# Conformer depthwise convolution split between VectorE and TensorE, with the layernorm statistics moved one side step earlier

A Trainium2 kernel in raw Bass, reviewed for correctness before it was run.

## The reference

~~~python
import math
import jax, jax.numpy as jnp
from jax import lax
import numpy as np
D_MODEL = 1024
BATCH = 1
SEQ = 256
DEPTH = 2
CHUNK = 64
N_META = 16
BLOCK_Q = 128
MIX_WIDTH = D_MODEL
A_HEADS = 8
A_HEAD_DIM = (MIX_WIDTH // 2) // A_HEADS
A_WIDTH = A_HEADS * A_HEAD_DIM
B_GROUPS = 8
B_WIDTH = MIX_WIDTH // 2
B_CONV = 3
AB_IN = 3 * A_WIDTH + 3 * B_WIDTH
CF_INNER = D_MODEL
CF_CONV = 31
PEER_HEADS = 8
PEER_KEY_DIM = 256
PEER_HALF = PEER_KEY_DIM // 2
N_KEYS = 128
N_EXPERTS = N_KEYS * N_KEYS
PEER_TOPK = 16
PEER_BLOCK = 128
N_EVEN = (DEPTH + 1) // 2
N_ODD = DEPTH // 2
EPS = 1e-6
kernel_name = "hybrid_stickbreak_shortconv_conformer_peer"
def rmsnorm(x, g):
    xf = x.astype(jnp.float32)
    y = xf * lax.rsqrt(jnp.mean(xf * xf, axis=-1, keepdims=True) + EPS) * g.astype(jnp.float32)
    return y.astype(x.dtype)
def layernorm(x, g, b):
    xf = x.astype(jnp.float32)
    mu = jnp.mean(xf, axis=-1, keepdims=True)
    var = jnp.mean(jnp.square(xf - mu), axis=-1, keepdims=True)
    y = (xf - mu) * lax.rsqrt(var + EPS) * g.astype(jnp.float32) + b.astype(jnp.float32)
    return y.astype(x.dtype)
def causal_depthwise_conv(x, w):
    K, C = w.shape
    return lax.conv_general_dilated(
        x, w[:, None, :].astype(x.dtype), window_strides=(1,), padding=[(K - 1, 0)],
        dimension_numbers=('NWC', 'WIO', 'NWC'), feature_group_count=C)
def stick_breaking_attention(q, k, v):
    B, H, L, dh = q.shape
    nb = L // BLOCK_Q
    qb = q.reshape(B, H, nb, BLOCK_Q, dh).transpose(2, 0, 1, 3, 4)
    key_pos = jnp.arange(L)
    scale = 1.0 / math.sqrt(dh)
    def block(args):
        q_blk, start = args
        z = jnp.einsum('bhqd,bhkd->bhqk', q_blk, k).astype(jnp.float32) * scale
        q_pos = start + jnp.arange(BLOCK_Q)
        mask = key_pos[None, :] < q_pos[:, None]
        log_beta = jax.nn.log_sigmoid(z)
        log_not = jnp.where(mask, jax.nn.log_sigmoid(-z), 0.0)
        log_w = log_beta + lax.cumsum(log_not, axis=3, reverse=True) - log_not
        w = jnp.where(mask, jnp.exp(log_w), 0.0)
        return jnp.einsum('bhqk,bhkd->bhqd', w.astype(v.dtype), v)
    out = lax.map(block, (qb, jnp.arange(nb, dtype=jnp.int32) * BLOCK_Q))
    return out.transpose(1, 2, 0, 3, 4).reshape(B, H, L, dh)
def mixer_ab(y, w_in, conv_w, w_out):
    B, L, _ = y.shape
    proj = y @ w_in
    q, k, v, gate_b, gate_c, h = jnp.split(proj, 6, axis=-1)
    to_heads = lambda t: t.reshape(B, L, A_HEADS, A_HEAD_DIM).transpose(0, 2, 1, 3)
    a_out = stick_breaking_attention(to_heads(q), to_heads(k), to_heads(v))
    a_out = a_out.transpose(0, 2, 1, 3).reshape(B, L, A_WIDTH)
    b_out = gate_b * causal_depthwise_conv(gate_c * h, conv_w)
    return jnp.concatenate([a_out, b_out], axis=-1) @ w_out
def mixer_conformer(y, w_pw1, b_pw1, conv_w, conv_b, ln_g, ln_b, w_pw2, b_pw2):
    z = y @ w_pw1 + b_pw1
    a, g = jnp.split(z, 2, axis=-1)
    z = a * jax.nn.sigmoid(g)
    z = causal_depthwise_conv(z, conv_w) + conv_b
    z = jax.nn.silu(layernorm(z, ln_g, ln_b))
    return z @ w_pw2 + b_pw2
def peer(y, w_q, sub_keys, u, v):
    B, L, D = y.shape
    T = B * L
    yt = y.reshape(T, D)
    q = (yt @ w_q).reshape(T, PEER_HEADS, 2, PEER_HALF)
    s = jnp.einsum('thpc,pnc->thpn', q, sub_keys).astype(jnp.float32)
    val, idx = lax.top_k(s, PEER_TOPK)
    cand = val[:, :, 0, :, None] + val[:, :, 1, None, :]
    cand_idx = idx[:, :, 0, :, None] * N_KEYS + idx[:, :, 1, None, :]
    top_val, top_pos = lax.top_k(cand.reshape(T, PEER_HEADS, PEER_TOPK * PEER_TOPK), PEER_TOPK)
    expert = jnp.take_along_axis(cand_idx.reshape(T, PEER_HEADS, -1), top_pos, axis=-1)
    gate = jax.nn.softmax(top_val, axis=-1).astype(y.dtype)
    nb = T // PEER_BLOCK
    def block(args):
        xb, eb, gb = args
        ub = jnp.take(u, eb, axis=0)
        act = gb * jax.nn.gelu(jnp.einsum('thkd,td->thk', ub, xb), approximate=False)
        vb = jnp.take(v, eb, axis=0)
        return jnp.einsum('thk,thkd->td', act, vb)
    out = lax.map(block, (yt.reshape(nb, PEER_BLOCK, D),
                          expert.reshape(nb, PEER_BLOCK, PEER_HEADS, PEER_TOPK),
                          gate.reshape(nb, PEER_BLOCK, PEER_HEADS, PEER_TOPK)))
    return out.reshape(B, L, D)
def setup_inputs(seed: int = 0) -> dict:
    key = jax.random.key(seed)
    ks = jax.random.split(key, 20)
    n = lambda k, shape, s: jax.random.normal(k, shape, jnp.float32) * s
    D = D_MODEL
    return {
        "x": n(ks[0], (BATCH, SEQ, D), 1.0),
        "meta_tokens": n(ks[1], (N_META, D), 1.0),
        "mix_norm_g": 1.0 + n(ks[2], (DEPTH, D), 0.02),
        "ffn_norm_g": 1.0 + n(ks[3], (DEPTH, D), 0.02),
        "final_norm_g": 1.0 + n(ks[4], (D,), 0.02),
        "ab_w_in": n(ks[5], (N_EVEN, D, AB_IN), D ** -0.5),
        "ab_conv_w": n(ks[6], (N_EVEN, B_CONV, B_WIDTH), B_CONV ** -0.5),
        "ab_w_out": n(ks[7], (N_EVEN, MIX_WIDTH, D), MIX_WIDTH ** -0.5),
        "cf_w_pw1": n(ks[8], (N_ODD, D, 2 * CF_INNER), D ** -0.5),
        "cf_b_pw1": n(ks[9], (N_ODD, 2 * CF_INNER), 0.02),
        "cf_conv_w": n(ks[10], (N_ODD, CF_CONV, CF_INNER), CF_CONV ** -0.5),
        "cf_conv_b": n(ks[11], (N_ODD, CF_INNER), 0.02),
        "cf_ln_g": 1.0 + n(ks[12], (N_ODD, CF_INNER), 0.02),
        "cf_ln_b": n(ks[13], (N_ODD, CF_INNER), 0.02),
        "cf_w_pw2": n(ks[14], (N_ODD, CF_INNER, D), CF_INNER ** -0.5),
        "cf_b_pw2": n(ks[15], (N_ODD, D), 0.02),
        "peer_w_q": n(ks[16], (DEPTH, D, PEER_HEADS * PEER_KEY_DIM), D ** -0.5),
        "peer_sub_keys": n(ks[17], (DEPTH, 2, N_KEYS, PEER_HALF), PEER_HALF ** -0.5),
        "peer_u": n(ks[18], (DEPTH, N_EXPERTS, D), D ** -0.5),
        "peer_v": n(ks[19], (DEPTH, N_EXPERTS, D), PEER_HEADS ** -0.5),
    }
def reference(x, meta_tokens, mix_norm_g, ffn_norm_g, final_norm_g, ab_w_in, ab_conv_w,
              ab_w_out, cf_w_pw1, cf_b_pw1, cf_conv_w, cf_conv_b, cf_ln_g, cf_ln_b,
              cf_w_pw2, cf_b_pw2, peer_w_q, peer_sub_keys, peer_u, peer_v):
    B, S, D = x.shape
    L = S + N_META
    Lp = -(-L // BLOCK_Q) * BLOCK_Q
    h = jnp.concatenate([
        jnp.broadcast_to(meta_tokens.astype(x.dtype)[None], (B, N_META, D)),
        x,
        jnp.zeros((B, Lp - L, D), x.dtype)], axis=1)
    for i in range(DEPTH):
        y = rmsnorm(h, mix_norm_g[i])
        if i % 2 == 0:
            j = i // 2
            h = h + mixer_ab(y, ab_w_in[j], ab_conv_w[j], ab_w_out[j])
        else:
            j = i // 2
            h = h + mixer_conformer(y, cf_w_pw1[j], cf_b_pw1[j], cf_conv_w[j], cf_conv_b[j],
                                    cf_ln_g[j], cf_ln_b[j], cf_w_pw2[j], cf_b_pw2[j])
        y = rmsnorm(h, ffn_norm_g[i])
        h = h + peer(y, peer_w_q[i], peer_sub_keys[i], peer_u[i], peer_v[i])
    h = rmsnorm(h, final_norm_g)
    return h[:, N_META:N_META + S, :]
_drawn_inputs = setup_inputs
def setup_inputs(seed=0):
    import zlib
    import numpy as np
    out = dict(_drawn_inputs(seed))
    spreads = {}
    factors = {'final_norm_g': 2.882,
     'cf_b_pw1': 3.456,
     'cf_ln_g': 3.454,
     'cf_ln_b': 3.677,
     'cf_b_pw2': 2.72}
    for name, (base, spread) in spreads.items():
        noise = np.random.default_rng([zlib.crc32(name.encode()), seed]).standard_normal(out[name].shape)
        drawn = base * np.exp(spread * noise) if base else spread * noise
        out[name] = __import__('jax').numpy.asarray(drawn.astype(out[name].dtype))
    for name, factor in factors.items():
        out[name] = (out[name] * factor).astype(out[name].dtype)
    return out
~~~

## The kernel before

This version passed the check below.

Parts that the change does not touch are left out, as marked.

~~~python
import concourse.bass as bass
from concourse import mybir
from contextlib import ExitStack
def hybrid_trunk(nc, x, meta_tokens, mix_norm_g, ffn_norm_g, final_norm_g, ab_w_in, ab_conv_w, ab_w_out,
                 cf_w_pw1, cf_b_pw1, cf_conv_w, cf_conv_b, cf_ln_g, cf_ln_b, cf_w_pw2, cf_b_pw2,
                 peer_w_q, peer_sub_keys, peer_u, peer_v, out):
    f32, u32 = mybir.dt.float32, mybir.dt.uint32
    ALU, ACT = mybir.AluOpType, mybir.ActivationFunctionType
    AX = mybir.AxisListType.X
    P = 128
    D = x.shape[2]
    C = D // P
    META = meta_tokens.shape[0]
    SEQ = x.shape[1]
    L = META + SEQ
    TILES = SEQ // P
    AH = 8
    AW = D // 2
    DH = AW // AH
    AC = AW // P
    KC = ab_conv_w.shape[1]
    CK = cf_conv_w.shape[1]
    H = 8
    NK = peer_sub_keys.shape[2]
    NE = peer_u.shape[1]
    TOPK = 16
    GT = P // H
    EPS = 1e-6
    LOW = -3.0e38
    NB = 4
    NU = 8
    KT = [(0, P), (P, P), (2 * P, L - 2 * P)]
    KW = [L - k0 for k0, _ in KT]
    KO = [0, KW[0], KW[0] + KW[1]]
    ZW = sum(KW)
    ctx = ExitStack()
    with ctx:
        def sb(name, shape, dt=f32):
            return ctx.enter_context(nc.sbuf_tensor(name, shape, dt))
        def sem(name):
            return ctx.enter_context(nc.semaphore(name))
# ... lines 42 to 69 left out
        NPAR = 2 * C + 2 * C + KC * AC + 2 * C + 5 * C - C
# ... lines 71 to 104 left out
        BLOCKS = [(0, L - P, META), (L - P, P, L - P)]
        BW = L - P
# ... lines 107 to 127 left out
        Z = carve(AH, ZW)
        A = carve(AH, ZW)
        S = carve(AH, ZW)
        WQ = 4
        wq0 = rowsV.rearrange("p (i k) d -> p i (k d)", i=WQ).rearrange("p i (c n) -> p i c n", c=C)
        ps = ctx.enter_context(nc.psum_tensor("ps", [P, 8, 512], f32))
# ... lines 134 to 151 left out
        assert n == NPAR <= P
        def par(name, i):
            return params[:, prow[name] + i:prow[name] + i + 1]
        keys_dram = peer_sub_keys.rearrange("l s n c -> n (l s) c")
# ... lines 156 to 165 left out
        s_tpe = sem("s_tpe")
        s_sq = sem("s_sq")
        s_ss = sem("s_ss")
        s_rms = sem("s_rms")
        s_y = sem("s_y")
        s_proj = sem("s_proj")
        s_bank = [sem(f"s_bank{b}") for b in range(2)]
        s_vt = sem("s_vt")
        s_vte = sem("s_vte")
        s_z = sem("s_z")
        s_ze = sem("s_ze")
        s_zz = sem("s_zz")
        s_abs = sem("s_abs")
        s_e0 = sem("s_e0")
        s_ln = sem("s_ln")
        s_spl = sem("s_spl")
        s_spm = sem("s_spm")
        s_suf = sem("s_suf")
        s_lw = sem("s_lw")
        s_ew = sem("s_ew")
        s_wm = sem("s_wm")
        s_av = sem("s_av")
        s_ave = sem("s_ave")
        s_b = sem("s_b")
        s_pad = sem("s_pad")
        s_res = sem("s_res")
        s_gz = sem("s_gz")
        s_cv = sem("s_cv")
        s_mu = sem("s_mu")
        s_xc = sem("s_xc")
        s_xn = sem("s_xn")
        s_sz = sem("s_sz")
        s_chain = sem("s_chain")
        s_qg = sem("s_qg")
        s_yg = sem("s_yg")
        s_sc = sem("s_sc")
        s_yr = sem("s_yr")
        s_top = sem("s_top")
        s_exp = sem("s_exp")
        s_idx = sem("s_idx")
        s_idv = sem("s_idv")
        s_u = [sem(f"s_u{k}") for k in range(TOPK)]
        s_v = [sem(f"s_v{k}") for k in range(TOPK)]
        s_dot = sem("s_dot")
        s_gel = sem("s_gel")
        s_m = sem("s_m")
        s_vm = sem("s_vm")
# ... lines 213 to 223 left out
        def hold(eng, name, s, value):
            eng.wait_ge(s, value)
            if not isinstance(value, int):
                eng.sem_inc(s_turn[name], 1)
        w_in, w_out = ab_w_in[0], ab_w_out[0]
        w_pw1, w_pw2 = cf_w_pw1[0], cf_w_pw2[0]
        w_q = [peer_w_q[i] for i in range(2)]
        SEQW = [("in", w_in, 24), ("out", w_out, 8)]
# ... lines 232 to 242 left out
        sums_before = {"in": 1, "out": 1, "q0A": 2, "q0B": 2}
        for i in range(len(BLOCKS)):
            sums_before.update({"pw1%d" % i: 3 + 4 * i, "pw2%d" % i: 5 + 4 * i, "q1%d" % i: 6 + 4 * i})
        def turn(name, k):
            return first[name] + k + 2 * sums_before[name]
        G0, G1 = L // GT, SEQ // GT
        N = G0 + G1
        GB = BLOCKS[1][0] // GT
        SIDE = 8
        assert GB + SIDE == G0 and G0 + SIDE < N - 1
        def token(n, layer):
            return n * GT - layer * (G0 - 1) * GT
        def layer_of(n):
            return int(n >= G0)
        def step(n):
            if isinstance(n, int) and GB <= n < GB + 2 * SIDE:
                return (n - GB) // SIDE, (n - GB) % SIDE
            return 0, None
        def pipeline(eng, body):
            body(0, 0, False, True)
            with eng.Fori(1, GB) as n:
                body(n, 0, True, True)
            for n in range(GB, GB + 2 * SIDE):
                body(n, layer_of(n), True, True)
            with eng.Fori(GB + 2 * SIDE, N - 1) as n:
                body(n, 1, True, True)
            body(N - 1, 1, True, False)
        block = ctx.enter_context(nc.Block())
        @block.sync
        def _(sp):
            for i in range(TILES):
                sp.dma_start(xin[:, i, :], x[0, i * P:(i + 1) * P, :]).then_inc(s_x, 16)
            sp.dma_start(min_[0:META, :], meta_tokens).then_inc(s_x, 16)
            def chunk(w, b, col):
                return sp.dma_start(wring[:, b, :, :], w.rearrange("(c p) n -> p c n", p=P)[:, :, col]).then_inc(s_w[b], 16)
            for name, w, k in SEQW:
                if first[name] == 0:
                    for b in range(NB):
                        chunk(w, b, bass.ts(b, P))
                    lo = 1
                else:
                    lo = 0
                with sp.Fori(lo, k // NB) if k // NB - lo > 1 else ExitStack() as r:
                    if k // NB - lo <= 1:
                        r = lo
                    for b in range(NB):
                        sp.wait_ge(s_proj, first[name] + r * NB + b - NB + 1)
                        if name[:3] == "pw1":
                            col = bass.ds(r * (NB // 2 * P) + (b % 2) * D + b // 2 * P, P)
                        else:
# ... lines 293 to 303 left out
        def _(pool):
            nc.gpsimd.memset(ident[:, :], 0.0).then_inc(s_const, 1)
            nc.gpsimd.memset(ones[:, :], 1.0).then_inc(s_const, 1)
            nc.gpsimd.memset(epsc[:, :], EPS).then_inc(s_const, 1)
# ... lines 308 to 312 left out
            nc.gpsimd.affine_select(out=tri[:, :], in_=ones[:, :], compare_op=ALU.is_ge, fill=0.0, base=0,
                                    pattern=[[-1, P]], channel_multiplier=1).then_inc(s_const, 1)
            nc.gpsimd.memset(gz[:, :, 0:CK - 1], 0.0).then_inc(s_pad, 1)
            pool.wait_ge(s_tpe, 8)
            nc.gpsimd.memset(cx[:, :, 0:KC - 1], 0.0).then_inc(s_pad, 1)
            nc.gpsimd.memset(Z[:, :, KO[2]:ZW], 0.0).then_inc(s_zz, 1)
            def mask(t, half, done):
                for (k0, kn), ko in zip(KT, KO):
                    v = t[0:kn, half * (AH // 2):(half + 1) * (AH // 2), ko:ko + kn]
                    nc.gpsimd.affine_select(out=v, in_=v, compare_op=ALU.is_gt, fill=0.0, base=0,
                                            pattern=[[0, AH // 2], [1, kn]], channel_multiplier=-1).then_inc(done, 1)
            for half in range(2):
                pool.wait_ge(s_spl, half + 1)
                mask(S, half, s_spm)
            for half in range(2):
                pool.wait_ge(s_ew, half + 1)
                mask(A, half, s_wm)
            def gathers(n, layer, before, after):
# ... lines 331 to 343 left out
            pool.sem_inc(s_idv, 1)
            pool.wait_ge(s_y, 2)
            with pool.Fori(0, N) as n:
                gathers(n, 0, True, True)
        @block.scalar
        def _(act):
# ... lines 350 to 356 left out
            act.dma_start(kin, keys_dram).then_inc(s_keys, 16)
            act.dma_start(cin[0:CK, :], cf_conv_w[0]).then_inc(s_cw, 16)
            act.dma_start(gfin[:, :], final_norm_g.unsqueeze(0).to_broadcast([GT, D])).then_inc(s_gf, 16)
            for i in range(TILES):
                act.wait_ge(s_tp, 1 + 2 * i)
                act.copy(hT[:, 0:4, META + i * P:META + (i + 1) * P],
                         ps[:, 1 + 2 * i, :].rearrange("p (c t) -> p c t", t=P)).then_inc(s_tpe, 1)
            act.wait_ge(s_tp, 5)
            act.copy(hT[:, :, 0:META], ps[:, 5, 0:C * META].rearrange("p (c t) -> p c t", t=META)).then_inc(s_tpe, 1)
            def free_both(s, value):
                act.wait_ge(s, value)
                act.sem_inc(s_bank[0], 1)
                act.sem_inc(s_bank[1], 1)
            def root(m, w):
                act.wait_ge(s_ss, m)
                act.activation(rstd[:, 0:w], ps[:, 0, 0:w], ACT.Sqrt, bias=epsc[:, :], scale=1.0 / D).then_inc(s_rms, 1)
                free_both(s_rms, m)
            def evacuate(name, count, dst):
                n0 = first[name]
                with act.Fori(0, count // NB) as r:
                    for b in range(NB):
                        hold(act, "act", s_proj, n0 + r * NB + b + 1)
                        act.copy(dst(r, b), ps[:, b % 2, 0:L]).then_inc(s_bank[b % 2], 1)
            act.wait_ge(s_tpe, 5)
            act.activation(sq[:, :, :], hT[:, :, :], ACT.Square).then_inc(s_sq, 1)
            act.wait_ge(s_tp, 6)
            act.copy(params[:, :], ps[:, 1, 0:NPAR]).then_inc(s_tpe, 1)
# ... lines 384 to 386 left out
            act.wait_ge(s_tp, 8)
            act.copy(convT[:, :, :], ps[:, 7, 0:C * CK].rearrange("p (c k) -> p c k", k=CK)).then_inc(s_tpe, 1)
            act.wait_ge(s_tpe, 8)
            evacuate("in", 12, lambda r, b: proj[:, bass.ds(r * NB + b, 1), :].rearrange("p a t -> p (a t)"))
            act.wait_ge(s_zz, 1)
            for h in range(AH):
                act.wait_ge(s_z, h + 1)
                b = 2 + h % 6
                act.activation(Z[:, h, 0:KO[2]], ps[:, b, 0:KO[2]], ACT.Copy, scale=DH ** -0.5).then_inc(s_ze, 1)
                act.activation(Z[0:KT[2][1], h, KO[2]:ZW], ps[0:KT[2][1], b, KO[2]:ZW], ACT.Copy,
                               scale=DH ** -0.5).then_inc(s_ze, 1)
            HH = AH // 2
            for half in range(2):
                a = A[:, half * HH:(half + 1) * HH, :]
                act.wait_ge(s_ze, (half + 1) * AH)
                act.activation(a, Z[:, half * HH:(half + 1) * HH, :], ACT.Abs).then_inc(s_abs, 1)
                act.wait_ge(s_abs, half + 1)
                act.activation(a, a, ACT.Exp, scale=-1.0).then_inc(s_e0, 1)
                act.wait_ge(s_e0, half + 1)
                act.activation(a, a, ACT.Ln, bias=1.0).then_inc(s_ln, 1)
            for half in range(2):
                act.wait_ge(s_lw, (half + 1) * AH)
                act.activation(A[:, half * HH:(half + 1) * HH, :], Z[:, half * HH:(half + 1) * HH, :],
                               ACT.Exp).then_inc(s_ew, 1)
# ... lines 411 to 413 left out
            act.wait_ge(s_res, C)
            act.activation(sq[:, :, :], hT[:, :, :], ACT.Square).then_inc(s_sq, 1)
            root(2, L)
            def queries0(half, lo, hi):
                c0, wi, _ = BLOCKS["AB".index(half)]
                for k in range(lo, hi):
                    act.wait_ge(s_proj, first["q0" + half] + k + 1)
                    act.copy(qT[:, k // 2, k % 2, c0:c0 + wi], ps[:, k % 2, 0:wi]).then_inc(s_bank[k % 2], 1)
            def prepare(n, layer):
                if isinstance(n, int) and n in (0, G0):
                    q = ("q0A", 16) if n == 0 else ("q10", 16)
                    act.wait_ge(s_bank[0], 1 + turn(*q) // 2)
                    act.wait_ge(s_bank[1], 1 + turn(*q) // 2)
                if isinstance(n, int) and n == G0 + SIDE:
                    act.wait_ge(s_bank[0], 1 + turn("q11", 16) // 2)
                    act.wait_ge(s_bank[1], 1 + turn("q11", 16) // 2)
                if isinstance(n, int) and n == 1:
                    act.wait_ge(s_bank[0], 1 + turn("q0B", 16) // 2)
                    act.wait_ge(s_bank[1], 1 + turn("q0B", 16) // 2)
                if not (isinstance(n, int) and n == 0):
                    hold(act, "act", s_sc, n)
                act.copy(qg[:, :, :, :], qT[:, :, :, bass.ds(token(n, layer), GT)].rearrange("p h s t -> p s h t")
                         ).then_inc(s_qg, 1)
                if not (isinstance(n, int) and n == 0):
                    hold(act, "act", s_yr, n)
                act.copy(yg[:, :, :, :], yT[:, :, bass.ds(token(n, layer), GT)].unsqueeze(2)
                         .to_broadcast([P, C, H, GT])).then_inc(s_yg, 1)
            def exps(n):
                hold(act, "act", s_top, n + 1)
                act.activation(gexp[:, :], topv[:, :], ACT.Exp, bias=negm[:, :], accum_out=gsum[:, :]
                               ).then_inc(s_exp, 1)
            def early(n):
                w, j = step(n)
                if j == 1:
                    root(3 + 3 * w, BLOCKS[w][1])
                if j == 5:
                    root(4 + 3 * w, P)
                if j == 6:
                    root(5 + 3 * w, P)
            def beside(n):
                w, j = step(n)
                c0, wi, o0 = BLOCKS[w]
                if j in (1, 2):
                    if j == 2 or w:
                        act.wait_ge(s_gz, 2 * w + j - 1)
                    for c in range(C // 2):
                        act.wait_ge(s_proj, first["pw1%d" % w] + (j - 1) * C + 2 * c + 1)
                        act.activation(ga[:, c, 0:wi], ps[:, 0, 0:wi], ACT.Identity,
                                       bias=par("pw1_b", (j - 1) * (C // 2) + c)).then_inc(s_bank[0], 1)
                        act.wait_ge(s_proj, first["pw1%d" % w] + (j - 1) * C + 2 * c + 2)
                        act.activation(sg[:, c, 0:wi], ps[:, 1, 0:wi], ACT.Sigmoid,
                                       bias=par("pw1_b", C + (j - 1) * (C // 2) + c)).then_inc(s_bank[1], 1)
                if j == 5:
                    act.wait_ge(s_xn, w + 1)
                    for c in range(C):
                        act.activation(cv[:, c, :], cv[:, c, :], ACT.Silu, bias=par("ln_b", c), scale=par("ln_g", c)
                                       ).then_inc(s_sz, 1)
                    for c in range(C):
                        act.wait_ge(s_proj, first["pw2%d" % w] + c + 1)
                        act.activation(sqb[:, c, 0:P], ps[:, c % 2, 0:P], ACT.Identity, bias=par("pw2_b", c)
                                       ).then_inc(s_bank[c % 2], 1)
                if j in (6, 7):
                    for k in range(C):
                        kk = (j - 6) * C + k
                        act.wait_ge(s_proj, first["q1%d" % w] + kk + 1)
                        act.copy(qT[:, kk // 2, kk % 2, o0:o0 + P], ps[:, kk % 2, 0:P]).then_inc(s_bank[kk % 2], 1)
            def late(n):
                w, j = step(n)
                c0, wi, o0 = BLOCKS[w]
                if j == 0:
                    act.wait_ge(s_ha, 1 + n)
                    act.activation(sqb[:, :, 0:wi], hT[:, :, c0:c0 + wi], ACT.Square).then_inc(s_sq, 1)
                if j == 4:
                    act.wait_ge(s_xc, w + 1)
                    act.activation(sqb[:, :, 0:P], cv[:, :, :], ACT.Square).then_inc(s_sq, 1)
                if j == 5:
                    act.wait_ge(s_res, C + 1 + w)
                    act.activation(sqb[:, :, 0:P], hT[:, :, o0:o0 + P], ACT.Square).then_inc(s_sq, 1)
            def evacuate_output(n, layer):
                hold(act, "act", s_vm, 1 + n * TOPK)
                if layer == 0 or (isinstance(n, int) and n == G0 + 1):
                    hold(act, "act", s_ot, n)
                else:
                    hold(act, "act", s_fin, n - G0 - 1)
                act.copy(osb[:, :], po[0:GT, :, :].rearrange("p a b -> p (a b)")).then_inc(s_oe, 1)
            def residual_of(n):
                act.copy(hg[:, :, :], hT[:, :, bass.ds(token(n, 1), GT)]).then_inc(s_hg, 1)
            def root_of_output(n):
                hold(act, "act", s_oe, n)
                act.activation(sqo[:, :], osb[:, :], ACT.Square, accum_out=ssq[:, :]).then_inc(s_ssq, 1)
                hold(act, "act", s_ssq, n - G0)
                act.activation(rsq[:, :], ssq[:, :], ACT.Sqrt, bias=epsc[0:GT, :], scale=1.0 / D).then_inc(s_rsq, 1)
            def store(n):
                hold(act, "act", s_fin, n - 1 - G0)
                act.dma_start(out[0, bass.ds(token(n - 2, 1) - META, GT), :], rowsO[:, :]).then_inc(s_out, 16)
            def body(n, layer, before, after):
                lb = layer_of(n - 1) if isinstance(n, int) else layer
                nl = layer_of(n + 1) if isinstance(n, int) else layer
                last_step = step(n)[1] == SIDE - 1
                if after and not last_step:
                    prepare(n + 1, nl)
# ... lines 515 to 544 left out
        def _(pe):
# ... lines 546 to 556 left out
            last.then_inc(s_tp, 1)
            pe.wait_ge(s_par, 16 * len(loads))
            pe.wait_ge(s_tpe, 5)
            pe.transpose(ps[:, 1, 0:NPAR], pin[0:NPAR, :], ident[0:NPAR, 0:NPAR]).then_inc(s_tp, 1)
            def sums(src, w, s, ready, name):
                pe.wait_ge(*ready)
                t = turn(name, 0) // 2 - (2 if s is s_mu else 1)
                pe.wait_ge(s_bank[0], t + 1)
                for c in range(C):
                    last = pe.matmul(ps[:, 0, 0:w], ones[:, :], src[:, c, 0:w], start=(c == 0), stop=(c == C - 1))
                last.then_inc(s, 1)
            def chunk(name, k, b, rhs, w, r=0):
                pe.wait_ge(s_w[b], (r + (ring[name] + k) // NB) * 16 + 16)
                pe.wait_ge(s_bank[b % 2], r * (NB // 2) + turn(name, k) // 2 + 1)
                for c in range(C):
                    last = pe.matmul(ps[:, b % 2, 0:w], wring[:, b, c, :], rhs(c), start=(c == 0), stop=(c == C - 1))
# ... lines 573 to 585 left out
            last.then_inc(s_tp, 1)
            pe.wait_ge(s_y, 1)
            project("in", 12, lambda c: yT[:, c, :], L)
            pe.wait_ge(s_tpe, 8)
            def gates(lo):
                for k in range(lo, lo + 4):
                    chunk("in", k, k % NB, lambda c: yT[:, c, :], L)
            pe.wait_ge(s_bank[0], 1 + turn("in", 12) // 2)
            pe.wait_ge(s_bank[1], 1 + turn("in", 12) // 2)
            for t, (k0, kn) in enumerate(KT):
                for c in range(AC):
# ... lines 597 to 641 left out
            sums(sq, L, s_ss, (s_sq, 2), "q0A")
            pe.wait_ge(s_y, 2)
            def queries0(half):
                c0, wi, _ = BLOCKS["AB".index(half)]
                for k in range(16):
                    if k % (16 // WQ) == 0:
                        pe.wait_ge(s_wq[k // (16 // WQ)], 16)
                    pe.wait_ge(s_bank[k % 2], turn("q0" + half, k) // 2 + 1)
                    for c in range(C):
                        at = k % (16 // WQ) * P
# ... lines 652 to 663 left out
            def rows(n):
                hold(pe, "pe", s_yg, n + 1)
                hold(pe, "pe", s_dot, NU + n * TOPK)
                for c in range(C):
                    last = pe.transpose(yrep[:, c * P:(c + 1) * P], yg[:, c, :, :].rearrange("p h t -> p (h t)"),
                                        ident[:, :])
                last.then_inc(s_yr, 1)
            def values(n, layer):
# ... lines 672 to 676 left out
                for k in range(TOPK):
                    hold(pe, "pe", s_v[k], 16 * (n + 1))
                    for q in range(2):
                        last = pe.matmul(po[0:GT, q, :], mix[:, k, :], rowsV[:, k, 512 * q:512 * (q + 1)],
                                         start=(k == 0), stop=(k == TOPK - 1))
                    if k == 0 and layer:
                        for c in range(C):
                            q, at = c // 4, c % 4 * P
                            pe.matmul(po[0:GT, q, at:at + P], hg[:, c, :], ident[:, :], start=False, stop=False)
                    last.then_inc(s_vm, 1)
            def back(n):
                hold(pe, "pe", s_oe, n)
                hold(pe, "pe", s_ha, n)
                for c in range(C):
                    last = pe.transpose(pt[:, c, :], osb[:, c * P:(c + 1) * P], ident[0:GT, 0:GT])
                last.then_inc(s_ot, 1)
            def early(n):
                w, j = step(n)
                c0, wi, o0 = BLOCKS[w]
                if j == 1:
                    sums(sqb, wi, s_ss, (s_sq, 3 + 3 * w), "pw1%d" % w)
                if j == 5:
                    sums(sqb, P, s_ss, (s_sq, 4 + 3 * w), "pw2%d" % w)
                if j == 6:
                    sums(sqb, P, s_ss, (s_sq, 5 + 3 * w), "q1%d" % w)
            def beside(n):
                w, j = step(n)
                c0, wi, o0 = BLOCKS[w]
                if j in (1, 2):
                    pe.wait_ge(s_y, 3 + 2 * w)
                    for k in range((j - 1) * C, j * C):
                        chunk("pw1%d" % w, k, k % NB, lambda c: yT[:, c, c0:c0 + wi], wi)
                if j == 4:
                    sums(cv, P, s_mu, (s_cv, C * (w + 1)), "pw2%d" % w)
                if j == 5:
                    pe.wait_ge(s_sz, C * (w + 1))
                    for k in range(C):
                        chunk("pw2%d" % w, k, k % NB, lambda c: cv[:, c, :], P)
                if j in (6, 7):
                    pe.wait_ge(s_y, 4 + 2 * w)
                    for k in range((j - 6) * C, (j - 5) * C):
                        chunk("q1%d" % w, k, k % NB, lambda c: yT[:, c, o0:o0 + P], P)
            def body(n, layer, before, after):
                early(n)
                if before and (layer_of(n - 1) if isinstance(n, int) else layer) == 0:
                    back(n)
                last_step = step(n)[1] == SIDE - 1
                nl = layer_of(n + 1) if isinstance(n, int) else layer
                if after and not last_step:
                    scores(n + 1, nl)
                beside(n)
                if after and last_step:
# ... lines 729 to 737 left out
        def _(dve):
            chain = [0]
            def link(ins):
                chain[0] += 1
                ins.then_inc(s_chain, 1)
                dve.wait_ge(s_chain, chain[0])
            def norm(m, dst, src, gains, w, done):
                dve.wait_ge(s_rms, m)
                link(nc.vector.reciprocal(rstd[:, 0:w], rstd[:, 0:w]))
# ... lines 747 to 762 left out
            HH = AH // 2
            def gates(lo):
                for k in range(lo, lo + 4):
                    dve.wait_ge(s_proj, first["in"] + k + 1)
                    nc.vector.tensor_copy(proj[:, k, :], ps[:, k % 2, 0:L]).then_inc(s_bank[k % 2], 1)
            def softplus(half):
                sl = slice(half * HH, (half + 1) * HH)
                dve.wait_ge(s_ln, half + 1)
                nc.vector.scalar_tensor_tensor(out=S[:, sl, :].rearrange("p a b -> p (a b)"),
                                               in0=Z[:, sl, :].rearrange("p a b -> p (a b)"), scalar=0.0,
                                               in1=A[:, sl, :].rearrange("p a b -> p (a b)"), op0=ALU.max,
                                               op1=ALU.add).then_inc(s_spl, 1)
            def log_weights(half):
                for h in range(half * HH, (half + 1) * HH):
                    dve.wait_ge(s_suf, h + 1)
# ... lines 778 to 780 left out
                    z2 = Z[0:KT[2][1], h, KO[2]:ZW]
                    nc.vector.tensor_tensor(z2, z2, ps[0:KT[2][1], b, KO[2]:ZW], ALU.subtract).then_inc(s_lw, 1)
            gates(12)
            softplus(0)
# ... lines 785 to 787 left out
            gates(20)
            dve.wait_ge(s_pad, 2)
            for b in range(2):
                dve.wait_ge(s_bank[b], 1 + turn("in", 24) // 2)
            link(nc.vector.tensor_tensor(cx[:, :, KC - 1:], proj[:, 4 * AC:5 * AC, :], proj[:, 5 * AC:6 * AC, :], ALU.mult))
            log_weights(1)
# ... lines 794 to 805 left out
            for c in range(AC):
                dve.wait_ge(s_chain, done + c)
                nc.vector.tensor_tensor(mixT[:, AC + c, :], proj[:, 3 * AC + c, :], ct[:, c, :], ALU.mult).then_inc(s_b, 1)
            for c in range(C):
                dve.wait_ge(s_proj, first["out"] + c + 1)
                nc.vector.tensor_tensor(hT[:, c, :], hT[:, c, :], ps[:, c % 2, 0:L], ALU.add).then_inc(s_res, 1)
                dve.wait_ge(s_res, c + 1)
                dve.sem_inc(s_bank[c % 2], 1)
            def route(n, layer):
# ... lines 815 to 833 left out
                nc.vector.max(topv[:, 0:8], c1)
                nc.vector.tensor_scalar(idxf[:, 0, :], idx[:, 0, :], float(NK), None, ALU.mult)
                nc.vector.tensor_scalar(idxf[:, 1, :], idx[:, 1, :], float(layer * NE), None, ALU.add)
                dve.drain()
                nc.vector.max_index(topp[:, 0:8], topv[:, 0:8], c1)
                nc.vector.match_replace(c2, topv[:, 0:8], c1, LOW)
                nc.vector.tensor_scalar(negm[:, :], topv[:, 0:1], -1.0, None, ALU.mult)
                dve.drain()
                nc.vector.max(topv[:, 8:16], c2).then_inc(s_top, 1)
                dve.drain()
                nc.vector.max_index(topp[:, 8:16], topv[:, 8:16], c2)
                dve.drain()
                nc.vector.tensor_scalar(posu[:, 0, :], topp[:, :], 4, None, ALU.logical_shift_right)
                nc.vector.tensor_scalar(posu[:, 1, :], topp[:, :], 15, None, ALU.bitwise_and)
                dve.drain()
                nc.vector.tensor_copy(posf[:, :, :], posu[:, :, :])
                dve.drain()
                for s in range(2):
                    nc.vector.tensor_tensor(hot[:, s, :, :], posf[:, s, :].unsqueeze(2).to_broadcast([P, TOPK, TOPK]),
                                            iota16[:, :].unsqueeze(1).to_broadcast([P, TOPK, TOPK]), ALU.is_equal)
                dve.drain()
                for s in range(2):
                    nc.vector.tensor_tensor(hot[:, s, :, :], hot[:, s, :, :],
                                            idxf[:, s, :].unsqueeze(1).to_broadcast([P, TOPK, TOPK]), ALU.mult)
                dve.drain()
                nc.vector.tensor_reduce(out=picked[:, :, :], in_=hot[:, :, :, :], axis=AX, op=ALU.add)
                dve.drain()
                hold(dve, "dve", s_idv, n + 1)
                nc.vector.tensor_tensor(expU[:, :], picked[:, 0, :], picked[:, 1, :], ALU.add).then_inc(s_idx, 1)
            def convolve(chunks, o0):
                for k in range(CK if chunks else 0):
                    for c in chunks:
                        tap, src = convT[:, c, k:k + 1], gz[:, c, o0 + k:o0 + k + P]
                        if k == 0:
                            ins = nc.vector.tensor_scalar(cv[:, c, :], src, tap, par("cv_b", c), ALU.mult, ALU.add)
                        else:
                            dve.wait_ge(s_chain, chain[0] - len(chunks) + 1)
                            ins = nc.vector.scalar_tensor_tensor(out=cv[:, c, :], in0=src, scalar=tap, in1=cv[:, c, :],
                                                                 op0=ALU.mult, op1=ALU.add)
                        ins.then_inc(s_chain, 1)
                        chain[0] += 1
                if chunks:
                    dve.wait_ge(s_chain, chain[0])
                    dve.sem_inc(s_cv, len(chunks))
            def mid(n):
                w, j = step(n)
                c0, wi, o0 = BLOCKS[w]
                if j == 1:
                    norm(3 + 3 * w, yT[:, :, c0:c0 + wi], hT[:, :, c0:c0 + wi], ("mix_g", C), wi, s_y)
                if j == 4:
                    convolve((7,), o0)
                if j == 5:
                    dve.wait_ge(s_rms, 4 + 3 * w)
                    link(nc.vector.reciprocal(rstd[:, 0:P], rstd[:, 0:P]))
                    nc.vector.tensor_tensor(cv[:, :, :], cv[:, :, :], rstd[:, 0:P].unsqueeze(1).to_broadcast([P, C, P]),
                                            ALU.mult).then_inc(s_xn, 1)
                if j == 6:
                    norm(5 + 3 * w, yT[:, :, o0:o0 + P], hT[:, :, o0:o0 + P], ("ffn_g", C), P, s_y)
            def late(n):
                w, j = step(n)
                c0, wi, o0 = BLOCKS[w]
                if j in (1, 2):
                    for b in range(2):
                        dve.wait_ge(s_bank[b], 1 + turn("pw1%d" % w, j * C) // 2)
                    if j == 1:
                        dve.wait_ge(s_pad, 1)
                    half = slice((j - 1) * (C // 2), j * (C // 2))
                    nc.vector.tensor_tensor(gz[:, half, CK - 1 + c0:CK - 1 + c0 + wi], ga[:, :, 0:wi], sg[:, :, 0:wi],
                                            ALU.mult).then_inc(s_gz, 1)
                    dve.wait_ge(s_gz, 2 * w + j)
                convolve({1: (0, 1), 2: (2, 3, 4), 3: (5, 6)}.get(j, ()), o0)
                if j == 4:
                    dve.wait_ge(s_mu, w + 1)
                    link(nc.vector.tensor_scalar(mu[:, :], ps[:, 0, 0:P], 1.0 / D, None, ALU.mult))
                    dve.sem_inc(s_bank[0], 1)
                    dve.sem_inc(s_bank[1], 1)
                    nc.vector.tensor_tensor(cv[:, :, :], cv[:, :, :], mu[:, :].unsqueeze(1).to_broadcast([P, C, P]),
                                            ALU.subtract).then_inc(s_xc, 1)
                if j == 5:
                    for b in range(2):
                        dve.wait_ge(s_bank[b], 1 + turn("pw2%d" % w, C) // 2)
                    nc.vector.tensor_tensor(hT[:, :, o0:o0 + P], hT[:, :, o0:o0 + P], sqb[:, :, 0:P], ALU.add
                                            ).then_inc(s_res, 1)
            def body(n, layer, before, after):
                hold(dve, "dve", s_yr, n + 1)
                if not isinstance(n, int) or n:
                    hold(dve, "dve", s_gel, n)
                for k in range(TOPK):
                    hold(dve, "dve", s_u[k % NU], n * (16 * TOPK // NU) + 16 * (k // NU + 1))
                    row = rowsU[:, k % NU, :]
                    nc.vector.tensor_tensor_reduce(out=row, in0=row, in1=yrep, scale=1.0, scalar=0.0, op0=ALU.mult,
                                                   op1=ALU.add, accum_out=dots[:, k:k + 1]).then_inc(s_dot, 1)
                    if k == TOPK // 2 - 1:
                        mid(n)
                hold(dve, "dve", s_exp, n + 1)
                nc.vector.reciprocal(grec[:, :], gsum[:, :])
                hold(dve, "dve", s_gel, n + 1)
                dve.drain()
                nc.vector.scalar_tensor_tensor(out=coef[:, :], in0=gel[:, :], scalar=grec[:, :], in1=gexp[:, :],
                                               op0=ALU.mult, op1=ALU.mult)
                hold(dve, "dve", s_vm, 1 + n * TOPK)
                dve.drain()
                nc.vector.tensor_tensor(mix[:, :, :], coef[:, :].unsqueeze(2).to_broadcast([P, TOPK, GT]),
                                        sel[:, :].unsqueeze(1).to_broadcast([P, TOPK, GT]), ALU.mult).then_inc(s_m, 1)
                if after:
                    route(n + 1, layer_of(n + 1) if isinstance(n, int) else layer)
# ... lines 940 to 949 left out
            def finish(n):
# ... lines 951 to 956 left out
                nc.vector.scalar_tensor_tensor(out=rowsO[:, :], in0=osb[:, :], scalar=rsq[:, :], in1=gfin[:, :],
                                               op0=ALU.mult, op1=ALU.mult).then_inc(s_fin, 1)
            norm(2, yT[:, :, :], hT[:, :, :], ("ffn_g", 0), L, s_y)
            dve.wait_ge(s_pdve, 1)
# ... lines 961 to 964 left out
_INS = ['x', 'meta_tokens', 'mix_norm_g', 'ffn_norm_g', 'final_norm_g', 'ab_w_in', 'ab_conv_w', 'ab_w_out', 'cf_w_pw1',
        'cf_b_pw1', 'cf_conv_w', 'cf_conv_b', 'cf_ln_g', 'cf_ln_b', 'cf_w_pw2', 'cf_b_pw2', 'peer_w_q',
        'peer_sub_keys', 'peer_u', 'peer_v']
def kernel(**inputs):
# ... lines 969 to 974 left out
    for name in _INS:
        a = _np.ascontiguousarray(inputs[name])
        arrays[f"in_{name}_dram"] = a
        args.append(nc.dram_tensor(f"in_{name}_dram", a.shape, _mybir.dt.from_np(a.dtype), kind="ExternalInput").ap())
    shape = tuple(inputs["x"].shape)
    args.append(nc.dram_tensor("out_0_dram", shape, _mybir.dt.float32, kind="ExternalOutput").ap())
# ... lines 981 to 984 left out
~~~

## The change

The side work in each eight-step block spent most of VectorE's time on the 31-tap depthwise convolution. The change gives channel chunks 6 and 7 to TensorE, as 31 accumulating matmuls each against diagonal tap matrices that ScalarE builds in an eight-slot ring inside `sqb`. VectorE keeps chunks 0 to 5, two per step. With the convolution complete at step 3, the mean, variance, normalisation and Silu all fit in step 4, so the second pointwise matmul can begin at step 5 without waiting.

~~~diff
--- before.py
+++ after.py
@@ -190,8 +190,10 @@
         s_pad = sem("s_pad")
         s_res = sem("s_res")
         s_gz = sem("s_gz")
         s_cv = sem("s_cv")
+        s_dg = sem("s_dg")
+        s_dgu = sem("s_dgu")
         s_mu = sem("s_mu")
         s_xc = sem("s_xc")
         s_xn = sem("s_xn")
         s_sz = sem("s_sz")
@@ -267,8 +269,9 @@
             with eng.Fori(GB + 2 * SIDE, N - 1) as n:
                 body(n, 1, True, True)
             body(N - 1, 1, True, False)
         block = ctx.enter_context(nc.Block())
+        PECONV = (6, 7)
         @block.sync
         def _(sp):
             for i in range(TILES):
                 sp.dma_start(xin[:, i, :], x[0, i * P:(i + 1) * P, :]).then_inc(s_x, 16)
@@ -445,10 +448,8 @@
             def early(n):
                 w, j = step(n)
                 if j == 1:
                     root(3 + 3 * w, BLOCKS[w][1])
-                if j == 5:
-                    root(4 + 3 * w, P)
                 if j == 6:
                     root(5 + 3 * w, P)
             def beside(n):
                 w, j = step(n)
@@ -462,13 +463,24 @@
                                        bias=par("pw1_b", (j - 1) * (C // 2) + c)).then_inc(s_bank[0], 1)
                         act.wait_ge(s_proj, first["pw1%d" % w] + (j - 1) * C + 2 * c + 2)
                         act.activation(sg[:, c, 0:wi], ps[:, 1, 0:wi], ACT.Sigmoid,
                                        bias=par("pw1_b", C + (j - 1) * (C // 2) + c)).then_inc(s_bank[1], 1)
+                if j == 3:
+                    for i, c in enumerate(PECONV):
+                        for k in range(CK):
+                            m = (w * len(PECONV) + i) * CK + k
+                            if m >= C:
+                                act.wait_ge(s_dgu, m - C + 1)
+                            act.activation(sqb[:, m % C, 0:P], ident[:, :], ACT.Identity, scale=convT[:, c, k:k + 1]
+                                           ).then_inc(s_dg, 1)
+                    for i, c in enumerate(PECONV):
+                        act.wait_ge(s_dgu, (w * len(PECONV) + i + 1) * CK)
+                        act.activation(cv[:, c, :], ps[:, i, 0:P], ACT.Identity, bias=par("cv_b", c)).then_inc(s_cv, 1)
+                if j == 4:
+                    act.wait_ge(s_xc, w + 1)
+                    act.activation(sqb[:, :, 0:P], cv[:, :, :], ACT.Square).then_inc(s_sq, 1)
+                    root(4 + 3 * w, P)
                 if j == 5:
-                    act.wait_ge(s_xn, w + 1)
-                    for c in range(C):
-                        act.activation(cv[:, c, :], cv[:, c, :], ACT.Silu, bias=par("ln_b", c), scale=par("ln_g", c)
-                                       ).then_inc(s_sz, 1)
                     for c in range(C):
                         act.wait_ge(s_proj, first["pw2%d" % w] + c + 1)
                         act.activation(sqb[:, c, 0:P], ps[:, c % 2, 0:P], ACT.Identity, bias=par("pw2_b", c)
                                        ).then_inc(s_bank[c % 2], 1)
@@ -483,10 +495,12 @@
                 if j == 0:
                     act.wait_ge(s_ha, 1 + n)
                     act.activation(sqb[:, :, 0:wi], hT[:, :, c0:c0 + wi], ACT.Square).then_inc(s_sq, 1)
                 if j == 4:
-                    act.wait_ge(s_xc, w + 1)
-                    act.activation(sqb[:, :, 0:P], cv[:, :, :], ACT.Square).then_inc(s_sq, 1)
+                    act.wait_ge(s_xn, w + 1)
+                    for c in range(C):
+                        act.activation(cv[:, c, :], cv[:, c, :], ACT.Silu, bias=par("ln_b", c), scale=par("ln_g", c)
+                                       ).then_inc(s_sz, 1)
                 if j == 5:
                     act.wait_ge(s_res, C + 1 + w)
                     act.activation(sqb[:, :, 0:P], hT[:, :, o0:o0 + P], ACT.Square).then_inc(s_sq, 1)
             def evacuate_output(n, layer):
@@ -694,10 +708,10 @@
                 w, j = step(n)
                 c0, wi, o0 = BLOCKS[w]
                 if j == 1:
                     sums(sqb, wi, s_ss, (s_sq, 3 + 3 * w), "pw1%d" % w)
-                if j == 5:
-                    sums(sqb, P, s_ss, (s_sq, 4 + 3 * w), "pw2%d" % w)
+                if j == 4:
+                    sums(cv, P, s_mu, (s_cv, C * (w + 1)), "pw2%d" % w)
                 if j == 6:
                     sums(sqb, P, s_ss, (s_sq, 5 + 3 * w), "q1%d" % w)
             def beside(n):
                 w, j = step(n)
@@ -705,10 +719,19 @@
                 if j in (1, 2):
                     pe.wait_ge(s_y, 3 + 2 * w)
                     for k in range((j - 1) * C, j * C):
                         chunk("pw1%d" % w, k, k % NB, lambda c: yT[:, c, c0:c0 + wi], wi)
+                if j == 3:
+                    pe.wait_ge(s_pad, 1)
+                    pe.wait_ge(s_gz, 2 * w + 2)
+                    for i, c in enumerate(PECONV):
+                        pe.wait_ge(s_bank[i], turn("pw2%d" % w, 0) // 2 - 1)
+                        for k in range(CK):
+                            pe.wait_ge(s_dg, (w * len(PECONV) + i) * CK + k + 1)
+                            pe.matmul(ps[:, i, 0:P], sqb[:, ((w * len(PECONV) + i) * CK + k) % C, 0:P],
+                                      gz[:, c, o0 + k:o0 + k + P], start=(k == 0), stop=(k == CK - 1)).then_inc(s_dgu, 1)
                 if j == 4:
-                    sums(cv, P, s_mu, (s_cv, C * (w + 1)), "pw2%d" % w)
+                    sums(sqb, P, s_ss, (s_sq, 4 + 3 * w), "pw2%d" % w)
                 if j == 5:
                     pe.wait_ge(s_sz, C * (w + 1))
                     for k in range(C):
                         chunk("pw2%d" % w, k, k % NB, lambda c: cv[:, c, :], P)
@@ -859,9 +882,35 @@
                 nc.vector.tensor_reduce(out=picked[:, :, :], in_=hot[:, :, :, :], axis=AX, op=ALU.add)
                 dve.drain()
                 hold(dve, "dve", s_idv, n + 1)
                 nc.vector.tensor_tensor(expU[:, :], picked[:, 0, :], picked[:, 1, :], ALU.add).then_inc(s_idx, 1)
-            def convolve(chunks, o0):
+            def mid(n):
+                w, j = step(n)
+                c0, wi, o0 = BLOCKS[w]
+                if j == 1:
+                    norm(3 + 3 * w, yT[:, :, c0:c0 + wi], hT[:, :, c0:c0 + wi], ("mix_g", C), wi, s_y)
+                if j == 4:
+                    dve.wait_ge(s_mu, w + 1)
+                    link(nc.vector.tensor_scalar(mu[:, :], ps[:, 0, 0:P], 1.0 / D, None, ALU.mult))
+                    dve.sem_inc(s_bank[0], 1)
+                    dve.sem_inc(s_bank[1], 1)
+                    nc.vector.tensor_tensor(cv[:, :, :], cv[:, :, :], mu[:, :].unsqueeze(1).to_broadcast([P, C, P]),
+                                            ALU.subtract).then_inc(s_xc, 1)
+                if j == 6:
+                    norm(5 + 3 * w, yT[:, :, o0:o0 + P], hT[:, :, o0:o0 + P], ("ffn_g", C), P, s_y)
+            def late(n):
+                w, j = step(n)
+                c0, wi, o0 = BLOCKS[w]
+                if j in (1, 2):
+                    for b in range(2):
+                        dve.wait_ge(s_bank[b], 1 + turn("pw1%d" % w, j * C) // 2)
+                    if j == 1:
+                        dve.wait_ge(s_pad, 1)
+                    half = slice((j - 1) * (C // 2), j * (C // 2))
+                    nc.vector.tensor_tensor(gz[:, half, CK - 1 + c0:CK - 1 + c0 + wi], ga[:, :, 0:wi], sg[:, :, 0:wi],
+                                            ALU.mult).then_inc(s_gz, 1)
+                    dve.wait_ge(s_gz, 2 * w + j)
+                chunks = {1: (0, 1), 2: (2, 3), 3: (4, 5)}.get(j, ())
                 for k in range(CK if chunks else 0):
                     for c in chunks:
                         tap, src = convT[:, c, k:k + 1], gz[:, c, o0 + k:o0 + k + P]
                         if k == 0:
@@ -874,42 +923,13 @@
                         chain[0] += 1
                 if chunks:
                     dve.wait_ge(s_chain, chain[0])
                     dve.sem_inc(s_cv, len(chunks))
-            def mid(n):
-                w, j = step(n)
-                c0, wi, o0 = BLOCKS[w]
-                if j == 1:
-                    norm(3 + 3 * w, yT[:, :, c0:c0 + wi], hT[:, :, c0:c0 + wi], ("mix_g", C), wi, s_y)
                 if j == 4:
-                    convolve((7,), o0)
-                if j == 5:
                     dve.wait_ge(s_rms, 4 + 3 * w)
                     link(nc.vector.reciprocal(rstd[:, 0:P], rstd[:, 0:P]))
                     nc.vector.tensor_tensor(cv[:, :, :], cv[:, :, :], rstd[:, 0:P].unsqueeze(1).to_broadcast([P, C, P]),
                                             ALU.mult).then_inc(s_xn, 1)
-                if j == 6:
-                    norm(5 + 3 * w, yT[:, :, o0:o0 + P], hT[:, :, o0:o0 + P], ("ffn_g", C), P, s_y)
-            def late(n):
-                w, j = step(n)
-                c0, wi, o0 = BLOCKS[w]
-                if j in (1, 2):
-                    for b in range(2):
-                        dve.wait_ge(s_bank[b], 1 + turn("pw1%d" % w, j * C) // 2)
-                    if j == 1:
-                        dve.wait_ge(s_pad, 1)
-                    half = slice((j - 1) * (C // 2), j * (C // 2))
-                    nc.vector.tensor_tensor(gz[:, half, CK - 1 + c0:CK - 1 + c0 + wi], ga[:, :, 0:wi], sg[:, :, 0:wi],
-                                            ALU.mult).then_inc(s_gz, 1)
-                    dve.wait_ge(s_gz, 2 * w + j)
-                convolve({1: (0, 1), 2: (2, 3, 4), 3: (5, 6)}.get(j, ()), o0)
-                if j == 4:
-                    dve.wait_ge(s_mu, w + 1)
-                    link(nc.vector.tensor_scalar(mu[:, :], ps[:, 0, 0:P], 1.0 / D, None, ALU.mult))
-                    dve.sem_inc(s_bank[0], 1)
-                    dve.sem_inc(s_bank[1], 1)
-                    nc.vector.tensor_tensor(cv[:, :, :], cv[:, :, :], mu[:, :].unsqueeze(1).to_broadcast([P, C, P]),
-                                            ALU.subtract).then_inc(s_xc, 1)
                 if j == 5:
                     for b in range(2):
                         dve.wait_ge(s_bank[b], 1 + turn("pw2%d" % w, C) // 2)
                     nc.vector.tensor_tensor(hT[:, :, o0:o0 + P], hT[:, :, o0:o0 + P], sqb[:, :, 0:P], ALU.add
~~~

## The check

The check is the build for the chip, then a run in the instruction-level simulator with its race detector on. The run must end, and the outputs must be finite and agree with the reference within bounds. The ways it can end:

A. it passes
B. a data race: two accesses to the same memory (SBUF, PSUM or DRAM) that nothing orders, a PSUM bank conflict among them
C. a semaphore race: a wait that different increments can meet, or an increment or clear that is not ordered with a wait and can change what the wait sees
D. deadlock or hang: instructions wait on each other for ever, whether the build finds the cycle, the simulator stops, or the run times out
E. NaN or inf turns up in an output or on the way
F. wrong values: finite, but they differ from the reference by more than the check allows
G. a read of memory that was never written or still holds another tile's data, or an access out of bounds
H. the build refuses the kernel: no space, an operand or instruction that the hardware rules do not allow, or a check of the builder such as low-precision accumulation
I. the chip stops the program with an error

## The review, before the run

Sizes: L=272, C=8, CK=31. The blocks are (c0, wi, o0) = (0,144,16) and (144,128,144).

**Diagonal ring in `sqb`.** ScalarE writes slot `m % C` and raises `s_dg` to m+1. TensorE waits for `(w*2+i)*CK+k+1`, which is the same m+1, and raises `s_dgu` to m+1. Before reuse ScalarE waits `s_dgu >= m-C+1`, which is matmul m-8 complete.
- The first eight writes for w=0 have no `s_dgu` wait. For w=1 they wait on counts 55 to 62, already met.
- The earlier reader is the step 1 `sums(sqb, ...)`. ScalarE passed `root(3+3w)`, which waits on `s_ss`, so these writes are ordered.
- After the loop ScalarE waits for all 62(w+1) matmuls before the step 4 Square overwrites `sqb`.
- The step 5 writes follow `root(4+3w)`, so the variance matmuls have finished reading.

**PSUM banks 0 and 1.** TensorE waits `s_bank[i] >= turn("pw2",0)//2 - 1`. For w=0 that is first/2+4: baseline 1, first/2 chunk evacuations and three sums. This equals the threshold of the mean sum, so every pw1 evacuation is done.
- The convolution takes no turn of its own. The next writer of bank 0 is the mean sum, which first waits `s_cv >= C*(w+1)`; that count includes both ScalarE reads of banks 0 and 1.
- Bank 1 is next written by pw2, later still on TensorE.
- The later thresholds stay consistent: the mean frees both banks, the variance sum waits turn//2, and `root` frees both again.

**`s_cv` with two incrementers.** VectorE adds 2+2+2 and ScalarE adds 1+1, so 8 per block. The thresholds 8 and 16 are full totals, and no w=1 increment can occur before the w=0 wait: `s_mu` orders VectorE, and `s_xc` orders ScalarE.

**`gz`.** TensorE waits `s_gz >= 2w+2`, so both halves are written. Block 0 reads columns 16 to 173 and block 1 writes from 174, so they are disjoint. The pad is memset and covered by `s_pad`.

**`cv` and `rstd`.** ScalarE writes chunks 6 and 7 while VectorE writes 4 and 5, which is disjoint. For w=1 the earlier pw2 reads are behind ScalarE's `s_proj` waits. VectorE's multiply waits for `s_rms`, which follows Square through `s_sq` and `s_ss`. The next `root` follows ScalarE's `s_xn` wait.

**Deadlock.** Step 4 runs TensorE `early` (mean), VectorE `mid` (`s_xc`), ScalarE `beside` (Square), TensorE `beside` (variance), ScalarE `root`, VectorE `late` (`s_xn`), ScalarE `late` (Silu).
- The old step 5 already had TensorE early, VectorE mid, ScalarE beside, TensorE beside, ScalarE beside, VectorE late.
- The old step 4 already had ScalarE late behind VectorE late. The old TensorE `early(5)` already depended on VectorE `late(4)`, so the new dependence of `early(4)` on `late(3)` has a precedent.
- ScalarE's output evacuation must already precede `beside`, or the old steps 1 and 2 would have blocked at `back(n)`.
- The order of `s_sq`, `s_ss` and `s_rms` stays 3, 4, 5 plus 3w.

**Numerics and operands.** diag(tap) transposed times `gz` gives tap[p]·gz[p, o0+k+t], the old formula. Start and stop flags are right, and `cv_b` is added at evacuation. All data is fp32, and `scale` as a per-partition operand was already used for `ln_g`. ScalarE wrote `convT` and waited `s_tpe >= 8`. `ident` is ordered through `s_tp`. Two extra semaphores should fit within the 256 on the core that the Trainium skill's overview gives, of which some are reserved.

**Least trusted place.** The allocation of `sqb`, `ga` and `sg` is not shown. If `sqb` shared bytes with `ga` or `sg`, the first eight diagonals could overtake VectorE's step 2 gate product, because ScalarE does not itself wait `s_gz >= 2w+2` at step 3. The separate names and different shapes make sharing unlikely.

Chances: A 0.85, B 0.06, C 0.02, D 0.03, E 0.005, F 0.015, G 0.01, H 0.01, I 0.00.

Forecast: A.

## The result

The version passed the check.

## Which parts matter

Each of these was run through the same check:

- the change without its part at lines 466 to 488 (from `if j == 5:`) of the kernel before: deadlocked ("DeadlockException: Deadlock detected! / simulate(): machine quiescent with 41 timeline(s) still parked — deadlock: /   core 0 I-2749: parked on DeviceAcquire { device: Engine { engine: PE, component: WAIT_STAGE }, role: OTHER, parts: DeviceParts { mask: 65535, mode: 0 } }")

## Why

The version passed, so under the simulator and race detector the run ended with nothing unordered reported and values within bounds. One run with a part left out exists. The rest below is read from the code.

**ScalarE's part is needed for progress.** The left-out part holds ScalarE's steps 3 and 4 in `beside`, together with the move of Silu and Square. Without it nothing raises `s_dg`.
- TensorE still reaches `pe.wait_ge(s_dg, (w * len(PECONV) + i) * CK + k + 1)`. Its first value, at w=0, i=0, k=0, is 1, and it can never be met.
- In code order TensorE's mean sum comes later, in `early` of step 4. It needs `s_cv` at 8 while VectorE adds only 2+2+2, so it would be stuck too.
- The run deadlocked, and the message names the PE `WAIT_STAGE` among 41 parked timelines. It prints one of them, I-2749, and does not say which line of the kernel that is or which wait is unmet.

**The diagonal ring.** The two engines compute the same m. ScalarE waits `act.wait_ge(s_dgu, m - C + 1)`, so writing m=8 waits for matmul 0, which read the same slot. The counts carry on into w=1 because m starts at 62 there. Waiting for one matmul fewer would let ScalarE overwrite a tap still being read (not run).

**Banks 0 and 1.** The convolution takes no turn in the `s_bank` ledger.
- It waits `turn("pw2%d" % w, 0) // 2 - 1`. This equals the mean sum's threshold, since `sums` subtracts 2 for `s_mu` and then adds 1. All pw1 evacuations are counted by then.
- Dropping the `- 1` would make step 3 wait for an increment that VectorE gives only after the mean, in step 4: a deadlock (not run).
- The next writer of bank 0 is the mean sum, held by `(s_cv, C * (w + 1))`, whose 8 includes ScalarE's two evacuations.
- The evacuations raise `s_cv` and not `s_bank`, so every later threshold keeps its meaning.

**Two chunks, two banks.** ScalarE issues all 62 diagonals of a block before its first evacuation. TensorE therefore begins chunk 7 before chunk 6 is read. The output `ps[:, i, 0:P]` keeps them in different banks. At the same columns of one bank, the `start=(k == 0)` matmul of chunk 7 would have overwritten chunk 6 (not run).

**Statistics in one step.** The chain is mean sum, VectorE's subtraction (`s_xc`), ScalarE's Square (`s_sq`), variance sum (`s_ss`), `root` (`s_rms`), VectorE's multiply (`s_xn`), Silu. Each link waits for the one before. The chain fits in step 4 because the phases alternate: `early`, `mid`, `beside`, `late`. ScalarE's Square and `root` are in `beside` and its Silu in `late`, after VectorE's `late` multiply can run.

**Values.** The stationary operand is diag(tap), so the product is tap[p] times the shifted `gz`, as in the old formula. `cv_b` is added once, at evacuation.

**What the evidence does not settle.** Parts of the engine bodies, `first` and the allocation of `sqb` are not printed. That no cycle passes through those lines is known from the pass alone. The run says nothing of whether the change is faster.

## On a chip

The pass gives no measured time, so whether moving the two chunks to TensorE and ScalarE pays off is open; nothing shown measures it. The Trainium skill's ScalarE page says activation tables are approximate with per-function error, so the error of Silu and Sqrt on a chip would need its own comparison.

## The review in hindsight

The forecast was right. The deciding steps were the counts: m+1 against `s_dg`, `m - C + 1` against `s_dgu`, the bank threshold "equals the threshold of the mean sum", and 2+2+2 plus 1+1 making 8 for `s_cv`. The run with ScalarE's part left out agrees with that account: with no producer for `s_dg` the program stops.

The deadlock paragraph is the softer part. It argues partly from precedent in the old steps 4 and 5 and from "or the old steps 1 and 2 would have blocked at `back(n)`", because the order inside ScalarE's body is not printed. The pass bears the conclusion out. The named weak place, `sqb` sharing bytes with `ga` or `sg`, produced no reported race.

## What to carry to other kernels

When work moves to another engine through a ring, compute the slot index and both semaphore counts on each side, including the second block, where the counters do not restart. When an extra user borrows a PSUM bank from a turn ledger, find the threshold that means the earlier users are done, and the separate semaphore that holds back the next one. Check that every new wait has a producer, in the old code (as for TensorE's waits on `s_pad` and `s_gz`) or in the change (as for `s_dg`): here, with ScalarE's part left out, the run deadlocked.
